# A change to a kernel

A Trainium2 kernel in raw Bass. Each change is traced through the code before it is run; then its result is given, and at the end why.

## The inputs

From the reference program:

~~~python
D_MODEL = 1024
BATCH = 1
SEQ = 256
DEPTH = 2
GRID_W = 64
CTX_LEN = 256
HEAD_DIM = 64
ROPE_BASE = 10000.0
EPS = 1e-6
NEG_INF = -1e30
ATTN_SCALE = HEAD_DIM ** -0.5
Q_BLOCK = 128
CHUNK = 128
A_GROUPS = 4
A_GROUP_DIM = 128
A_WIDTH = A_GROUPS * A_GROUP_DIM
B_HEADS = 4
B_QK_WIDTH = 2 * B_HEADS * HEAD_DIM
B_V_DIM = 2 * HEAD_DIM
B_V_WIDTH = B_HEADS * B_V_DIM
KV_START = 2 * A_WIDTH + B_QK_WIDTH
EVEN_IN = 2 * A_WIDTH + 2 * B_QK_WIDTH + B_V_WIDTH
EVEN_OUT = A_WIDTH + B_V_WIDTH
C_HEADS = 16
C_KV_HEADS = 4
C_GROUP = C_HEADS // C_KV_HEADS
WINDOW = 128
C_Q_WIDTH = C_HEADS * HEAD_DIM
C_KV_WIDTH = C_KV_HEADS * HEAD_DIM
C_IN = C_Q_WIDTH + 2 * C_KV_WIDTH
FFN_HIDDEN = ((8 * D_MODEL + 3 * 256 - 1) // (3 * 256)) * 256
N_EVEN = (DEPTH + 1) // 2
N_ODD = DEPTH // 2
CHUNK_2 = 64
SWA_HEADS = 8
SWA_KV_HEADS = 2
SWA_GROUP = SWA_HEADS // SWA_KV_HEADS
SWA_WINDOW = 128
SWA_WIN_CHUNKS = (SWA_WINDOW + CHUNK_2 - 1) // CHUNK_2
RWKV_HEADS = 4
RWKV_W_RANK = 64
def setup_inputs(seed=0):
    out = dict(first_inputs(seed))
    for name, value in second_inputs(seed + 1).items():
        if name != "x":
            out[name + "_2"] = value
    return out
def setup_inputs(seed=0):
    import zlib
    import numpy as np
    out = dict(_drawn_inputs(seed))
    spreads = {}
    factors = {'norm1_g': 4.962,
     'norm2_g': 4.889,
     'sgu_b': 2.839,
     'diff_lq1': 8.0,
     'diff_lk1': 2.965,
     'diff_lq2': 2.913,
     'diff_subln_g': 6.918,
     'odd_sink': 8.0,
     'swa_sinks_2': 8.0,
     'rwkv_w_up_2': 4.546,
     'rwkv_a0_2': 8.0,
     'rwkv_k_k_2': 6.424,
     'rwkv_k_a_2': 4.824,
     'rwkv_gn_g_2': 5.117,
     'rwkv_gn_b_2': 8.0,
     'gate_bias_2': 4.828,
     'router_b_2': 5.618}
    for name, (base, spread) in spreads.items():
        noise = np.random.default_rng([zlib.crc32(name.encode()), seed]).standard_normal(out[name].shape)
        drawn = base * np.exp(spread * noise) if base else spread * noise
        out[name] = __import__('jax').numpy.asarray(drawn.astype(out[name].dtype))
    for name, factor in factors.items():
        out[name] = (out[name] * factor).astype(out[name].dtype)
    return out
~~~

## The kernel

This version passes the check below. Parts that the changes do not touch are left out, as marked.

~~~python
from contextlib import ExitStack
from itertools import product
import numpy as np
import concourse.bass as bass
from concourse import mybir
F32 = mybir.dt.float32
F32R = mybir.dt.float32r
U32 = mybir.dt.uint32
ALU = mybir.AluOpType
ACT = mybir.ActivationFunctionType
AX_X = mybir.AxisListType.X
P = 128
D = 1024
KD = D // P
T = 256
TC = 256
TT = T + TC
# ... lines 18 to 24 left out
TILES = [(k, rank, 1 if kind is HALF else n, kind) for k, (rank, kinds) in enumerate(ROUNDS) for n, kind in enumerate(kinds)]
# ... lines 26 to 37 left out
AHEAD = 4
# ... lines 39 to 64 left out
    at, out = 0, {}
# ... lines 66 to 69 left out
PO, NPAR = offsets(PARAM_COLS)
CO, NCON = offsets(CONST_COLS)
# ... lines 72 to 77 left out
def constants():
# ... lines 79 to 88 left out
    half = j % 32 < 16
# ... lines 90 to 112 left out
    low = (r // 2 == c64 // 2) & (r > c64)
    high = (r // 2 == c64 // 2) & (r < c64)
    put("inv0", -low.astype(np.float32))
    put("inv0t", -high.astype(np.float32))
# ... lines 117 to 121 left out
    return c
GROUP = 4
ADA_GROUPS = 24
ADA_FIRST = 4
# ... lines 126 to 132 stand in the diff
MERGED = 8
LEVEL_GATES = 4
LEVELS_OPEN = 2 * KD - 3
SCAN_OPEN, SCAN_FIRST, SCAN_NEXT, SCAN_MID = (4, 4), 0, 1, 2
TAIL_GATES = (5, 6, 21)
STEPS = 16
def mixer_fill():
# ... lines 140 to 144 left out
    gate(sum(SWA_OPEN) + STEPS // 2 * PAIR_FILL + sum(SWA_TAIL))
# ... lines 146 to 150 left out
    gate(FOX_OPEN + STEPS // 2 * PAIR_FILL + sum(FOX_TAIL))
# ... lines 152 to 162 left out
    gate(sum(SCAN_OPEN) + SCAN_FIRST + 3 * SCAN_NEXT + 4 * SCAN_MID + sum(TAIL_GATES))
    branch(KD)
    assert sum(n for kind, n in order if kind == "gate") == len(PAIRS) * KD
    assert sum(n for kind, n in order if kind == "branch") == len(PAIRS)
# ... lines 167 to 183 left out
    def tiles(name, idx, cols, k=KD, row=0, width=P):
# ... lines 185 to 189 left out
        for kk in range(KD):
# ... lines 191 to 196 left out
        for kk in range(KD):
# ... lines 198 to 200 left out
        for kk in range(KD):
# ... lines 202 to 224 left out
    for half in range(2):
# ... lines 226 to 234 left out
    for half in range(2):
# ... lines 236 to 242 left out
        for kk in range(KD):
# ... lines 244 to 246 left out
        for kk in range(KD):
# ... lines 248 to 278 left out
def build(nc, stream, experts, params, consts, xin, final_rows, out):
    with ExitStack() as ctx:
        def sb(name, *shape, dt=F32):
            return ctx.enter_context(nc.sbuf_tensor(name, [P, *shape], dt))
        def sem(name):
            return ctx.enter_context(nc.semaphore(name))
# ... lines 285 to 288 left out
        with ExitStack() as weighing:
            weighing.enter_context(nc.sbuf_tensor("under_slots", [P, (RING + 2 * SPLIT) * CHUNK * P], F32))
            YEH = weighing.enter_context(nc.sbuf_tensor("YEH", [P, 2, D], F32R))
            YEL = weighing.enter_context(nc.sbuf_tensor("YEL", [P, 2, D], F32R))
        with ExitStack() as late:
            late.enter_context(nc.sbuf_tensor("under_late", [P, (RING + 2 * SPLIT) * CHUNK * P + KD * TT + NPAR + CO["rot"][0]], F32))
# ... lines 295 to 297 left out
        with ExitStack() as rounding:
            rounding.enter_context(nc.sbuf_tensor("under_rounded", [P, (RING + 2 * SPLIT) * CHUNK * P], F32))
            XR = rounding.enter_context(nc.sbuf_tensor("XR", [P, KD, TT], F32R))
        with ExitStack() as spare:
            spare.enter_context(nc.sbuf_tensor("under_x_low_more", [P, (RING + 2 * SPLIT) * CHUNK * P + KD * TT + X_MORE_AT], F32))
            X_LOW_MORE = spare.enter_context(nc.sbuf_tensor("X_LOW_MORE", [P, KD - X_LOW_TILES, T], F32R))
        with ExitStack() as second:
            second.enter_context(nc.sbuf_tensor("under_x_low", [P, (RING + 2 * SPLIT) * CHUNK * P + KD * TT + NPAR + X_LOW_AT], F32))
# ... lines 306 to 315 left out
        with ExitStack() as feed_forward:
            def ffb(name, *shape, dt=F32):
                return feed_forward.enter_context(nc.sbuf_tensor(name, [P, *shape], dt))
# ... lines 319 to 322 left out
        with ExitStack() as projecting:
            PH = projecting.enter_context(nc.sbuf_tensor("PH", [P, KD, TT], F32R))
            projecting.enter_context(nc.sbuf_tensor("gap0", [P, 4096], F32))
            CL = projecting.enter_context(nc.sbuf_tensor("CL", [P, KD, TT], F32R))
            CH1 = projecting.enter_context(nc.sbuf_tensor("CH1", [P, KD, T], F32R))
            PL = projecting.enter_context(nc.sbuf_tensor("PL", [P, KD, TT], F32R))
        with ExitStack() as routing:
            def rtb(name, *shape, dt=F32):
                return routing.enter_context(nc.sbuf_tensor(name, [P, *shape], dt))
            WHE, WLE = rtb("WHE", PAIR_SPLIT, 2 * CHUNK * P, dt=F32R), rtb("WLE", PAIR_SPLIT, 2 * CHUNK * P, dt=F32R)
            XTH, XTL = rtb("XTH", 2, D, dt=F32R), rtb("XTL", 2, D, dt=F32R)
            rtb("apart_xe", 48)
            XEH, XEL = rtb("XEH", KD, 2, P, dt=F32R), rtb("XEL", KD, 2, P, dt=F32R)
            rtb("apart_he", 16)
            HEH, HEL = rtb("HEH", 2, FH, P, dt=F32R), rtb("HEL", 2, FH, P, dt=F32R)
# ... lines 338 to 349 left out
        with ExitStack() as ending:
            ending.enter_context(nc.sbuf_tensor("under_tokens", [P, 2 * KD * TT], F32))
# ... lines 352 to 355 left out
        PHN, PLN, CLN = narrow(PH), narrow(PL), narrow(CL)
        EARLY_HI, EARLY_LO = (buffer[:, :, NARROW:NARROW + T + 2] for buffer in (AH, AL))
        SHIFT_COL, GAIN_COL = T, T + 1
        A = sb("A", KD, TT)
        S = sb("S", SCR)
        bank = [ctx.enter_context(nc.psum_tensor(f"bank{i}", [P, 512], F32)) for i in range(8)]
        NORM, ADA = bank[6], bank[7]
        FIRST_NORM = bank[5]
# ... lines 364 to 371 stand in the diff
            return par[:, lo + a:(hi if b is None else lo + b)]
        def cn(name, a=0, b=None):
            lo, hi = CO[name]
            return con[:, lo + a:(hi if b is None else lo + b)]
# ... lines 376 to 384 left out
        def small(at, n):
            return smalls[:, at:at + n]
# ... lines 387 to 407 left out
        ident, sel8 = cn("ident"), cn("sel8").rearrange("p (e c) -> p e c", e=8)
        SQM = view(18432 - 4096, KD, TT)
# ... lines 410 to 412 left out
        ET = view(AT + 3072, 2, 512)
        mx, nm, sm, es, rc, r2 = (small(4 * n, 4) for n in range(6))
        nsink = small(24, 32)
# ... lines 416 to 421 stand in the diff
        VT = view(14336, 4, TT)
        ST6 = view(AT, 16, 6)
        MV2 = view(AT + 96, 16, 2)
# ... lines 425 to 520 left out
        ada_row, ada_copied = sem("ada_row"), sem("ada_copied")
# ... lines 522 to 530 left out
        at_s, at_m, at_e, at_n = sem("att_scores"), sem("att_max"), sem("att_exp"), sem("att_normed")
        at_t, at_tv, at_o, at_out = sem("att_turned"), sem("att_turned_copy"), sem("att_pv"), sem("att_out")
        lam_sum, lam_exp = sem("lam_sum"), sem("lam_exp")
        gelu_v, v_var, v_root, v_normed = sem("gelu_v"), sem("v_var"), sem("v_root"), sem("v_normed")
        ready = sem("ready")
        gate_mm, gate_kept, gate_used = sem("gate_mm"), sem("gate_kept"), sem("gate_used")
# ... lines 537 to 543 stand in the diff
        router_kept = sem("router_kept")
        router_clear = sem("router_clear")
        route_mm, route_tables, slot_kept = sem("route_mm"), sem("route_tables"), sem("slot_kept")
        mask_ready, ranked, ranks_ready = sem("mask_ready"), sem("ranked"), sem("ranks_ready")
# ... lines 548 to 562 left out
        def unit(q, k, nk, mask, sink, vals, dst, last=True, bias=None, half=None):
            return dict(q=q, k=k, nk=nk, mask=mask, sink=sink, vals=vals, dst=dst, last=last, bias=bias, half=half)
        def units_even():
            us = []
            for h in range(4):
                for half in range(2):
                    k0 = half * T
                    for qt in range(2):
                        q0 = half * T + qt * P
                        for s in range(2):
                            b = s * HD
                            us.append(unit(Q0[b:b + HD, h, q0:q0 + P], K0[b:b + HD, h, k0:TT], TT - k0, None, None,
                                           [VV[:, t, h * P:(h + 1) * P] for t in range(2 * half, 4)],
                                           CAT0[:, 4 + h, q0:q0 + P], last=s == 1))
# ... lines 577 to 626 left out
        def _(sp):
# ... lines 628 to 632 left out
            def gate_fetched(g):
                if g in (0, PREP_ENDS[0], PREP_ENDS[1]):
                    sp.wait_ge(h_hi, PREP_PLACES[(0, PREP_ENDS[0], PREP_ENDS[1]).index(g)][4])
# ... lines 636 to 711 left out
        def _(pe):
# ... lines 713 to 742 left out
            def split_tile(o, hi, lo, k, fresh=False, hidden=False):
                for kk in range(k):
                    if fresh:
# ... lines 746 to 749 left out
                    c = slice(n % CHUNK * P, (n % CHUNK + 1) * P)
# ... lines 751 to 756 left out
                        ins.then_inc(split_begun, 1)
                    read_signal(pe.matmul(o, wh, lo(kk), start=False, stop=False))
                    ins = pe.matmul(o, wl, hi(kk), start=False, stop=kk == k - 1)
# ... lines 760 to 768 stand in the diff
                    pe.wait_ge(w_taken, s - st["gated"] + 1)
                    for t, (o, tt) in enumerate(zip(units, tts)):
                        wh, wl = (W[:, s % SPLIT, t * P:(t + 1) * P] for W in (WH, WL))
                        ins = pe.matmul(o, wh, hi(kk, tt), start=kk == 0, stop=False)
                        if t == 0:
                            ins.then_inc(split_begun, 1)
                        read_signal(pe.matmul(o, wh, lo(kk, tt), start=False, stop=False))
                        ins = pe.matmul(o, wl, hi(kk, tt), start=False, stop=kk == KD - 1)
                        if kk == KD - 1:
                            ins.then_inc(gemm_done, 1)
                    st["n"] += CHUNK
                    st["s"] += 1
            def early_group(ni):
                width = T if early_shift(ni) is None else T + 2
                units = [unit_begin()[:, 0:width] for _ in range(GROUP)]
                for kk in range(KD):
# ... lines 785 to 787 left out
                    for t, o in enumerate(units):
                        wh, wl = (W[:, s % SPLIT, t * P:(t + 1) * P] for W in (WH, WL))
                        hi, lo = EARLY_HI[:, kk, 0:width], early_lo_of(ni)[:, kk, 0:width]
# ... lines 791 to 793 left out
                        read_signal(pe.matmul(o, wh, lo, start=False, stop=False))
# ... lines 795 to 800 left out
                for tile_ in range(GROUP, EARLY_TILES):
                    early_tile(ni, unit_begin()[:, 0:width], width, tile_ == EARLY_TILES - 1)
            def early_tile(ni, o, width, last):
                for kk in range(KD):
# ... lines 805 to 810 left out
                    hi, lo = EARLY_HI[:, kk, 0:width], early_lo_of(ni)[:, kk, 0:width]
# ... lines 812 to 814 left out
                    read_signal(pe.matmul(o, wh, lo, start=False, stop=False))
                    ins = pe.matmul(o, wl, hi, start=False, stop=kk == KD - 1)
                    if last and kk < KD - 1:
# ... lines 818 to 840 left out
            def projection_group(*tts, apart=False):
                hi, lo = (PHN, PLN) if apart else (PH, PL)
                split_group(tts, lambda kk, tt: hi[:, kk, 0:tt], lambda kk, tt: lo[:, kk, 0:tt])
                st["alo"] += KD
            def projection(tt, m=P, fresh=False, apart=False):
                hi, lo = (PHN, PLN) if apart else (PH, PL)
# ... lines 847 to 854 stand in the diff
                norm_end(ni, tt)
            def split_tok_tiles(tiles, n, apart=False):
                hi, lo = (PHN, PLN) if apart else (PH, PL)
                units = [unit_begin()[:, 0:n * P] for _ in range(tiles)]
                for kk in range(KD):
# ... lines 860 to 864 left out
                    for t, o in enumerate(units):
                        tok = slice(t * P, (t + 1) * P)
# ... lines 867 to 869 left out
                        pe.matmul(o, lo[:, kk, tok], wh, start=False, stop=False)
# ... lines 871 to 879 left out
            def ada_quad(rows, g, h):
                lo, hi = next(b for b in ADA_BATCHES if b[0] <= g < b[1])
                gi, last = g - lo, g == hi - 1
                for q in range(4):
# ... lines 884 to 887 left out
                    ins = pe.matmul(rows[32 * q:32 * q + 8, :], cs[:, at:at + 8], w, start=gi == 0 and h == 0,
                                    stop=last and h == 1)
                    if kk < KD - 1 or not last:
# ... lines 891 to 894 left out
            def ada_turn(row):
                b = st["ada"]
                lo, hi = ADA_BATCHES[b]
                pe.wait_ge(ada_copied, b + 1)
# ... lines 899 to 955 left out
            def attention(us, kind, early, late=None):
# ... lines 957 to 976 left out
                for p in range(pairs + 2):
# ... lines 978 to 980 left out
                    if 1 <= p <= pairs:
                        if kind != "odd":
                            pe.wait_ge(at_n, a0 + 2 * p)
                            if p >= 2:
                                pe.wait_ge(at_tv, t0 + p - 1)
                        for s in (2 * p - 2, 2 * p - 1):
# ... lines 987 to 989 left out
                            if kind == "odd":
                                pe.wait_ge(at_n, a0 + s + 1)
# ... lines 992 to 1044 left out
            def branches(n):
                for p in range(st["p"], st["p"] + n):
                    i, j = PAIRS[p]
                    chunk, at, last = branch_place(st["layer"], p)
# ... lines 1049 to 1144 left out
            def back_to_tokens(k, halves=(0, 1)):
                for half in halves:
                    for i, _, kind in sides(k):
                        pe.wait_ge(e_yl, down_count(k, half, i))
                        for t in range(2):
                            o, last = bank[4 + 2 * half + t], i == len(TILES) - 1
# ... lines 1151 to 1201 left out
            def token_unit(k, p, q, kks):
                s, w = split_pair(p) % PAIR_SPLIT, 2 * unit_width(q)
                for kk in kks:
                    if k == 0 and q == 0:
                        pe.wait_ge(t_xl, kk + 1)
                    hi, lo = token_rows(XEH, kk), token_rows(XEL, kk)
# ... lines 1208 to 1247 left out
            def expert_round(k):
                hosted = HOSTED.get(k)
                for r in range(TILE_PAIRS):
                    p = TILE_PAIRS * k + r
                    q = min(r // 4, UNITS - 1)
                    if r == 0:
# ... lines 1254 to 1259 left out
                        if HALF in ROUNDS[k][1]:
                            pe.wait_ge(e_xb, sum(HALF in kinds for _, kinds in ROUNDS[:k + 1]))
# ... lines 1262 to 1313 left out
            def ffn_part(tt, ni=None, early=None):
# ... lines 1315 to 1319 left out
                for f in range(FH):
                    if f >= 2 if early is None else f >= EARLY_TILES // 2:
                        for half in range(2):
                            split_tile(unit_begin()[:, 0:tt], lambda kk: ah[:, kk, 0:tt], lambda kk: al[:, kk, 0:tt], KD,
                                       fresh=early is not None and f == EARLY_TILES // 2 and half == 0)
# ... lines 1325 to 1348 left out
            for j in range(GROUP, 12):
                projection(TT)
                pe.wait_ge(gemm_free, tile_unit(j - GROUP) + 1)
# ... lines 1352 to 1355 left out
            for t in range(4):
                b = unit_begin()
                for g in range(4):
                    mm(b[:, g * P:(g + 1) * P], VG[:, t, g * P:(g + 1) * P], pr("sgu_w", g * P, (g + 1) * P),
# ... lines 1360 to 1372 stand in the diff
            def ada_early(p):
                ada_slot(2 * p)
            def ada_late(p):
                ada_slot(2 * p + 1)
            def ada_odd(t):
# ... lines 1378 to 1380 left out
                if i == 8:
                    pe.wait_ge(ada_copied, len(ADA_BATCHES) - 1)
                ada_quad(ROWS_ODD, ADA_EVEN + i // 2, i % 2)
            def ada_odd_early(p):
# ... lines 1385 to 1401 stand in the diff
            for j in range(GROUP, 10 + GROUP):
                if j < 10:
                    projection(T)
                pe.wait_ge(gemm_free, u_q + tile_unit(j - GROUP) + 1)
                dup_unit(cn("rot"), kq_tile(j - GROUP)[:, 0:T], T)
# ... lines 1407 to 1412 left out
            pe.wait_ge(ada_copied, len(ADA_BATCHES))
# ... lines 1414 to 1416 left out
            out_projection(CH1, CLN, T, 3)
            ffn(2, T, 4, early=3)
            for l in range(2):
                early_group(4 + 2 * l)
                for j in range(EARLY_TILES, 22):
                    projection(T, fresh=j == EARLY_TILES, apart=True)
# ... lines 1423 to 1579 left out
        def _(act):
            st = dict(u=0, a=0, t=0, g=0, tmp=0, c=0, h=0, ada=0, p=0, pair=0, early=0)
            def f(o, i, fn, **kw):
                return nc.scalar.activation(o, i, fn, **kw)
            def copy_rows(rows, row):
                act.wait_ge(ada_row, st["ada"] + 1)
                f(row[:, :], rows[:, :], ACT.Copy).then_inc(ada_copied, 1)
# ... lines 1587 to 1601 left out
            def early_norm(ni, high, bias, eps, begin, limits):
# ... lines 1603 to 1624 left out
                for j in range(KD):
# ... lines 1626 to 1630 left out
                    if bias is None:
                        f(high[:, j, 0:T], X[:, j, 0:T], ACT.Copy).then_inc(n_a, 1)
                    else:
                        f(high[:, j, 0:T], SQ[:, j, 0:T], ACT.Identity, bias=bias(j, 0)).then_inc(n_a, 1)
# ... lines 1635 to 1637 left out
            def norm_root(ni, tt, eps):
                act.wait_ge(n_mm, ni + 1)
                if early_root(ni):
                    f(token_root[:, 0:tt // P], NORM[:, 0:tt // P], ACT.Sqrt, bias=eps).then_inc(n_root, 1)
                    return
                f(RS[:, 0:tt], (NORM if ni else FIRST_NORM)[:, 0:tt], ACT.Sqrt, bias=eps).then_inc(n_root, 1)
# ... lines 1644 to 1656 left out
            def x_written(ni, bias):
                for j in range(KD):
                    act.wait_ge(n_x, KD * ni + j + 1)
                    f(X[:, j, 0:T], SQ[:, j, 0:T], ACT.Identity, bias=bias(j, 0)).then_inc(n_out, 1)
                    if ni == 7:
                        f(token_rows(XEH, j), SQ[:, j, 0:T], ACT.Identity, bias=bias(j, 0)).then_inc(t_xh, 1)
            def attention(us, kind, gates_at=None):
# ... lines 1664 to 1677 left out
                for s in range(len(us)):
                    u, a, p = us[s], a0 + s, s // 2
                    act.wait_ge(at_m, a + 1)
                    if s >= 4:
                        if us[s - 4]["last"]:
                            act.wait_ge(at_t, t0 + (s - 3 if kind == "odd" else p - 1))
                        else:
                            act.wait_ge(at_n, a - 2)
                    src = bank[s % 4][:, 0:u["nk"]] if u["mask"] is None else SM[:, a % 2, 0:u["nk"]]
                    c = slice(a % 4, a % 4 + 1)
                    ins = f(E[:, a % 4, 0:u["nk"]], src, ACT.Exp, bias=nm[:, c], scale=SCALE, accum_out=sm[:, c])
                    if u["sink"] is not None:
                        ins = f(es[:, c], SINK(u["sink"]), ACT.Exp, bias=nm[:, c])
# ... lines 1691 to 1700 left out
                    if kind == "even":
                        if s == 3:
                            f(PH[:, 0:4, :], CAT0[:, 0:4, :], ACT.Copy).then_inc(a_hi, 1)
                        if s % 12 == 11:
# ... lines 1705 to 1714 stand in the diff
                if kind == "odd":
                    copy_rows(ROWS_ODD, ROWM1)
                if kind == "even":
# ... lines 1718 to 1723 left out
            def diff_part(n):
                return n // 2, slice(n % 2 * T, (n % 2 + 1) * T)
            def diff_square(n):
# ... lines 1727 to 1736 stand in the diff
                f(PH[:, 4 + h, cols], CAT0[:, 4 + h, cols], ACT.Copy).then_inc(a_hi, 1)
            def gates(l, n):
                for p in range(st["p"], st["p"] + n):
# ... lines 1740 to 1744 left out
                    f(gate_slot(p), bank[6 + g % 2][:, 0:T], ACT.Tanh, scale=0.5,
                      bias=pr(f"gate_b_{l}", i * KD + j, i * KD + j + 1)).then_inc(gate_kept, 1)
# ... lines 1747 to 1761 left out
            def project_limits(k):
                return [PROJ_START[k] + max(KD, 2 * (j + 1)) + AHEAD for j in range(KD)]
            def down_limits(c0):
                return [c0 + down_chunks(j) + AHEAD for j in range(KD)]
            def ffn_part(c0, tt, last, between, early):
                u0 = st["u"]
                for q in range(FH):
                    u = u0 + 2 * q
                    high_to(c0 + gate_chunks(q) + AHEAD)
                    if early and q < EARLY_TILES // 2:
                        high_to(c0 + gate_chunks(EARLY_TILES // 2) + AHEAD + q + 1)
                    if early and q < EARLY_TILES // 2:
                        act.wait_ge(early_gate, st["early"] + q + 1)
                        f(TMP[:, q % 2, 0:T], TMP[:, q % 2, 0:T], ACT.Silu, bias=shifts_of[:, 4 * q:4 * q + 1]).then_inc(act_tmp, 1)
# ... lines 1776 to 1878 left out
            def experts():
# ... lines 1880 to 1884 left out
                f(small(160, 1), pr("eps6"), ACT.Sqrt)
                for t in range(2):
                    act.wait_ge(z_var, t + 1)
                    f(ROOT[:, t:t + 1], MOMENTS[:, t, 1:2], ACT.Sqrt, bias=pr("eps5_scaled")).then_inc(z_root, 1)
# ... lines 1889 to 1893 left out
            f(small(160, 1), pr("eps6"), ACT.Sqrt)
# ... lines 1895 to 1897 left out
            norm_root(0, TT, pr("eps6"))
            copy_rows(ROWS_EVEN, ROWM)
            st["c"] = PROJ_START[0]
            high_to(PROJ_START[0] + AHEAD)
            norm_written(0, TT, PH, norm_sh(0, 0))
# ... lines 1903 to 1912 left out
            f(VRS, VRS, ACT.Sqrt, bias=pr("eps6")).then_inc(v_root, 1)
            act.wait_ge(lam_sum, 1)
            f(lam[:, 2:4], lam[:, 0:2], ACT.Exp).then_inc(lam_exp, 1)
            st["u"] = 20
# ... lines 1917 to 1926 stand in the diff
            tail = ffn(0, 2, TT)
            parts_stored(0)
            norm(2, TT, PH, norm_sh(1, 0), pr("eps6"), **tail)
# ... lines 1930 to 1934 left out
            high_to(PROJ_START[3] + AHEAD)
# ... lines 1936 to 1938 left out
            early_norm(3, AHN, norm_sh(1, 1), pr("eps6"), begin=st["u"], limits=project_limits(3))
# ... lines 1940 to 1942 left out
            early_norm(4, PHN, None, pr("eps6"), **tail)
            for l in range(2):
# ... lines 1945 to 1953 left out
                f(FC[0:4, 3, :], FC[0:4, 3, :], ACT.Ln, bias=1.0).then_inc(fox_ln, 1)
# ... lines 1955 to 1964 left out
                f(KNORM, KNORM, ACT.Sqrt).then_inc(rw_given, 1)
# ... lines 1966 to 1974 left out
                f(YS, YS, ACT.Sqrt, bias=pr("epsgn")).then_inc(rw_given, 1)
# ... lines 1976 to 1986 left out
                def between(q):
                    if q == 1:
                        x_written(5, lambda j, s: pr("ln1b_0", j, j + 1))
# ... lines 1990 to 1998 left out
        def _(dve):
            V = nc.vector
            st = dict(u=0, a=0, g=0, tmp=0, chain=0, c=0, h=0, p=0, pair=0)
            def link(ins):
                st["chain"] += 1
                ins.then_inc(dve_chain, 1)
                dve.wait_ge(dve_chain, st["chain"])
# ... lines 2006 to 2016 left out
            def mark(semaphore, before=None):
# ... lines 2018 to 2021 left out
                V.memset(small(140 + slot, 1), 0.0).then_inc(semaphore, 1)
# ... lines 2023 to 2157 left out
            def projections(k, outs, limit, ni=None, tt=T, taken=0):
                end, done = PROJ_START[k] + taken, 0
                st["c"] = max(st["c"], end)
                for d, chunks, put in outs:
                    end += chunks
                    low_to(min(PROJ_START[k] + limit, end + AHEAD))
# ... lines 2164 to 2175 left out
            def input_low(high, low, src, n0):
                for j in range(KD):
                    dve.wait_ge(a_hi, n0 + j + 1)
                    V.tensor_tensor(low[:, j, 0:T], src[:, j, 0:T], high[:, j, 0:T].bitcast(F32),
                                    ALU.subtract).then_inc(a_lo, 1)
            def grouped(j):
                return KD if j == 0 else 0 if j < GROUP else 2
            def tok(dsts, chunks):
                return [(d, chunks if i == 0 else 0, None) for i, d in enumerate(dsts)]
            def rope(q, j):
                b = take()[:, 0:T]
                dve.wait_ge(gemm_free, st["u"] - 1)
# ... lines 2188 to 2198 stand in the diff
                dve.wait_ge(a_hi, 1 + n + 1)
                ins = V.tensor_tensor(CL[:, 4 + h, cols], CAT0[:, 4 + h, cols], PH[:, 4 + h, cols].bitcast(F32), ALU.subtract)
                if n % 2:
                    ins.then_inc(a_lo, 1)
            def attention(us, kind):
                diff, pairs = kind == "even", len(us) // 2
                a0, g0 = st["a"], st["g"]
                def normalise(s):
                    u, a = us[s], a0 + s
                    c = slice(a % 4, a % 4 + 1)
                    e = E[:, a % 4, 0:u["nk"]]
                    dve.wait_ge(at_e, a + 1)
# ... lines 2211 to 2223 stand in the diff
                for s in range(len(us)):
                    if diff:
                        if s == 6:
# ... lines 2227 to 2236 stand in the diff
                    dve.wait_ge(at_s, a + 1)
                    if s >= 2:
                        dve.wait_ge(at_e, a - 1)
# ... lines 2240 to 2243 left out
                        link(V.reduce_max(mx[:, c], b, AX_X))
                    if u["sink"] is not None:
                        V.tensor_scalar(nm[:, c], mx[:, c], -SCALE, nsink[:, u["sink"]:u["sink"] + 1],
# ... lines 2247 to 2258 stand in the diff
            def branches(l, n):
                for p in range(st["p"], st["p"] + n):
                    i, j = PAIRS[p]
                    b, kept = take()[:, 0:T], gate_slot(p)
                    dve.wait_ge(gate_kept, l * len(PAIRS) + p + 1)
                    if i == 0:
                        free(V.scalar_tensor_tensor(ACC[:, j, :], kept, 1.0, b, ALU.add, ALU.mult))
                        V.memset(small(161 + KD * l + j, 1), 0.0).then_inc(gate_used, 1)
# ... lines 2267 to 2275 left out
            def low_to(upto):
                while st["c"] < min(upto, CHUNKS):
                    c, s = st["c"], split_index(st["c"])
                    dve.wait_ge(w_hi, s - gates_before(c) + 1)
                    V.tensor_tensor(WL[:, s % SPLIT, :], ring[:, c % RING, :], WH[:, s % SPLIT, :].bitcast(F32),
                                    ALU.subtract).then_inc(w_taken, 1)
                    for g in preps_of(c):
                        dve.wait_ge(prep_hi, g + 1)
                        V.tensor_tensor(prep_low(g).bitcast(F32R), prep_low(g), prep_high(g), ALU.subtract).then_inc(prep_lo, 1)
                    st["c"] += 1
# ... lines 2286 to 2335 left out
            def tokens_low(n):
# ... lines 2337 to 2339 left out
                low, high = (by_halves(x[:, n // 2, at]) for x in (XTL, XTH))
                V.tensor_tensor(low, token_sum(n // 2, n % 2), high.bitcast(F32), ALU.subtract).then_inc(xt_lo, 1)
# ... lines 2342 to 2380 left out
            def token_low(k, q):
                dve.wait_ge(t_hh, UNITS * k + q + 1)
                for n in range(unit_width(q) // P):
                    high = HEH[:, :, 2 * q + n, :].bitcast(F32)
# ... lines 2385 to 2613 left out
            def modulation(l, lo, hi):
# ... lines 2615 to 2617 left out
                bias = pr(f"ada_b{l}", lo, hi).unsqueeze(2).broadcast_to([P, hi - lo, 2])
# ... lines 2619 to 2655 left out
            link(V.memset(small(159, 1), 0.0))
            low_to(PROJ_START[0] + 38)
# ... lines 2658 to 2661 left out
            low_to(PROJ_START[0] + 40)
            ll = pr("lqk").rearrange("p (a b) -> p a b", a=4)
            V.tensor_tensor_reduce(SQM[:, 7, 0:64], ll[:, 0, :], ll[:, 1, :], 1.0, 0.0, ALU.mult, ALU.add, lam[:, 0:1])
            V.tensor_tensor_reduce(SQM[:, 7, 64:128], ll[:, 2, :], ll[:, 3, :], 1.0, 0.0, ALU.mult, ALU.add,
                                   lam[:, 1:2]).then_inc(lam_sum, 1)
            dve.wait_ge(v_root, 1)
            link(V.reciprocal(VRS, VRS))
# ... lines 2669 to 2675 left out
            link(V.tensor_tensor(lam[:, 5:6], lam[:, 3:4], lam[:, 2:3], ALU.subtract))
            link(V.tensor_scalar(lam[:, 4:5], lam[:, 5:6], -LAM_INIT, None, ALU.add))
            link(V.tensor_scalar(lam[:, 6:7], pr("subln"), 1.0 - LAM_INIT, None, ALU.mult))
            copy_units([VV[:, t, :] for t in range(4)])
            sgub = pr("sgu_b").rearrange("p (g c) -> p g c", g=4)
            for t in range(4):
                b = take()[:, :].rearrange("p (g c) -> p g c", g=4)
                link(V.tensor_tensor(CAT0[:, 0:4, t * P:(t + 1) * P], b, sgub, ALU.add))
                free(V.tensor_tensor(CAT0[:, 0:4, t * P:(t + 1) * P], CAT0[:, 0:4, t * P:(t + 1) * P],
                                     U0[:, :, t * P:(t + 1) * P], ALU.mult))
            settled()
            go()
# ... lines 2688 to 2698 stand in the diff
            link(gains(0, 1, "n2g"))
            projections(1, [(X[:, j, :], grouped(j), lambda d, b, j=j: residual_parts(j, b, TT, lambda j, s: mod[:, 0, 16 + j, s:s + 1]))
                            for j in range(KD)], 16 + AHEAD, 1, TT)
# ... lines 2702 to 2707 left out
            norm(2, TT, lambda j, s: modg[:, 2, j, s:s + 1], lambda j, s: mod[:, 1, j, s:s + 1], PH, PL)
            link(V.tensor_scalar(nsink[:, 0:16], pr("odd_sink"), -1.0, None, ALU.mult))
            low_to(PROJ_START[2] + KD + AHEAD)
            copy_units([kq_tile(j) for j in range(GROUP)])
            for j in range(GROUP, 10 + GROUP):
                if j < 10:
                    low_to(PROJ_START[2] + 2 * (j + 1) + AHEAD)
                    copy_units([kq_tile(j)])
                rope(kq_tile(j - GROUP)[:, 0:T], j - GROUP)
# ... lines 2717 to 2725 left out
            low_to(PROJ_START[3] + AHEAD)
# ... lines 2727 to 2730 left out
            projections(3, [(X[:, j, 0:T], grouped(j), lambda d, b, j=j: residual_parts(j, b, T, lambda j, s: mod[:, 1, 16 + j, s:s + 1]))
                            for j in range(KD)], 16 + AHEAD, 3, T)
            settled()
            early_norm(3, lambda j, s: modg[:, 3, j, s:s + 1], lambda j, s: mod[:, 1, 24 + j, s:s + 1], AHN, ALN,
                       FFN_START[2] + AHEAD, early_hidden_tiles(range(2)))
# ... lines 2736 to 2988 left out
EARLY_TILES = 6
# ... lines 2990 to 3005 left out
FFN_START, PROJ_START = stream_plan()[1:]
# ... lines 3007 to 3018 left out
assert sum(count for _, _, count, _, _ in PREP_PLACES) == len(GATES_OF_ALL)
# ... lines 3020 to 3036 left out
    return sum(n not in GATES_OF_ALL for n in range(c % RING, c + 1, RING))
# ... lines 3038 to 3066 left out
    return sum(tiles_of(n) for n in range(k))
# ... lines 3068 to 3107 left out
    at = TILE_PAIRS * rounds.index(k)
# ... lines 3109 to 3123 left out
def kernel(**inputs):
# ... lines 3125 to 3145 left out
    def put(name, v):
        lo, hi = PO[name]
# ... lines 3148 to 3168 left out
    for l in range(2):
# ... lines 3170 to 3177 left out
        lo, hi = PO[f"fbias_{l}"]
# ... lines 3179 to 3193 left out
~~~

## The check

Each version is built for the chip and then run in the instruction-level simulator with its race detector on. The run must end, and the outputs must be finite and agree with the reference within bounds. A version can fail by a data race, a semaphore race, a deadlock, NaN or inf, wrong values, a read of memory that it has not written, or a refusal by the build. The simulator fills memory that was never written with NaN and refuses most reads of bytes that still belong to an earlier tile.

## Change 1, to the kernel above

~~~diff
--- before.py
+++ after.py
@@ -126,7 +126,7 @@
 ADA_BATCHES = ((0, 4), (4, 8), (8, 12), (12, 16), (16, 20), (20, 24))
 ADA_EVEN = 16
 ADA_SLOTS = (0, 1, 2, 4, 5, 6, 8, 9, 13, 14, 15, 16, 18, 19, 20, 21, 25, 26, 27, 28, 30, 31, 32, 33)
-DIFF_SLOTS = (9, 13, 17, 21, 25, 29)
+HEAD_MEANS, HEAD_SPREAD = (13, 21, 29), (16, 18, 24, 26, 32, 34)
 PAIRS = [(i, j) for i in (0, 2, 3, 1) for j in range(KD)]
 PAIR_FILL, SWA_TAIL, FOX_TAIL = 4, (5, 4), (6, 6)
 SWA_OPEN, FOX_OPEN = (3, 4), 4
@@ -364,8 +364,10 @@
         ROWS_EVEN, ROWS_ODD = bank[6], bank[7]
         def ada_col(g):
             return (96 + T if g >= 12 else 0) + 2 * CHUNK * (g % 12)
-        def DIFF(n):
-            return bank[7][:, 96:96 + T] if n < 6 else bank[n - 6][:, 0:T]
+        def HEAD_MEAN(h):
+            return bank[7][:, 448:452] if h < 3 else bank[1][:, 0:4]
+        def HEAD_ROOT(n):
+            return bank[7][:, 96:96 + T] if n < 6 else bank[0][:, (n - 6) * T:(n - 5) * T]
         MEAN = bank[7]
         def pr(name, a=0, b=None):
             lo, hi = PO[name]
@@ -416,6 +418,7 @@
         lam = small(60, 8)
         cs = small(177, 8 * KD + 6)
         token_root = small(252, 4)
+        sum_square, head_root = small(270, 16), small(286, 4)
         shifts_of = small(256, 2 * EARLY_TILES)
         Q0, K0, U0, VG, VV = (view(2048 * n, 4, TT) for n in range(5))
         CAT0 = view(10240, KD, TT)
@@ -537,7 +540,7 @@
         prep_hi, prep_lo = sem("gate_weight_hi"), sem("gate_weight_lo")
         x_highs = sem("x_highs")
         diff_sq, diff_mean, diff_root = sem("diff_sq"), sem("diff_mean"), sem("diff_root")
-        diff_normed = sem("diff_normed")
+        diff_diag, diff_spread, diff_normed = sem("diff_diag"), sem("diff_spread"), sem("diff_normed")
         fox_pre, fox_e, fox_ln = sem("fox_pre"), sem("fox_exp"), sem("fox_log")
         rw_low, rw_asked, rw_given = sem("rw_low"), sem("rw_asked"), sem("rw_given")
         top_v, top_e = sem("top_v"), sem("top_e")
@@ -760,9 +763,11 @@
                     st["n"] += 1
                     st["s"] += n % CHUNK == CHUNK - 1
                 ins.then_inc(gemm_done, 1)
-            def split_group(tts, hi, lo, fresh=True):
+            def split_group(tts, hi, lo, fresh=True, between=None):
                 units = [unit_begin()[:, 0:tt] for tt in tts]
                 for kk in range(KD):
+                    if between is not None:
+                        between(kk)
                     if fresh:
                         pe.wait_ge(a_lo, st["alo"] + kk + 1)
                     n, s = st["n"], st["s"]
@@ -847,8 +852,8 @@
                 split_tile(unit_begin()[0:m, 0:tt], lambda kk: hi[:, kk, 0:tt], lambda kk: lo[:, kk, 0:tt], KD, fresh)
                 if fresh:
                     st["alo"] += KD
-            def out_projection(high, low, tt, ni):
-                split_group((tt,) * GROUP, lambda kk, n: high[:, kk, 0:n], lambda kk, n: low[:, kk, 0:n])
+            def out_projection(high, low, tt, ni, between=None):
+                split_group((tt,) * GROUP, lambda kk, n: high[:, kk, 0:n], lambda kk, n: low[:, kk, 0:n], between=between)
                 st["alo"] += KD
                 for j in range(GROUP, KD):
                     split_tile(unit_begin()[:, 0:tt], lambda kk: high[:, kk, 0:tt], lambda kk: low[:, kk, 0:tt], KD)
@@ -1360,13 +1365,16 @@
                        True, True, g == 3)
             ready_wait()
             def ada_slot(t):
-                b, r = divmod(t, 12)
-                if r == 1 and b or t == 35:
-                    if t > DIFF_SLOTS[0]:
-                        pe.wait_ge(diff_root, sum(d < t for d in DIFF_SLOTS))
+                if t == 25:
+                    pe.wait_ge(ada_copied, st["ada"] + 1)
+                if t in (13, 28, 35):
+                    if t > 13:
+                        pe.wait_ge(diff_normed, sum(d < t for d in HEAD_SPREAD))
                     ada_turn(ROWM)
-                if t in DIFF_SLOTS:
-                    diff_square_mean(DIFF_SLOTS.index(t))
+                if t in HEAD_MEANS:
+                    head_means(HEAD_MEANS.index(t))
+                if t in HEAD_SPREAD:
+                    head_spread(HEAD_SPREAD.index(t))
                 if t in ADA_SLOTS:
                     n = ADA_SLOTS.index(t)
                     ada_quad(ROWS_EVEN, ADA_FIRST + n // 2, n % 2)
@@ -1385,17 +1393,33 @@
                 ada_odd(2 * p)
             def ada_odd_late(p):
                 ada_odd(2 * p + 1)
-            def diff_square_mean(n):
-                pe.wait_ge(diff_sq, n + 1)
-                if 0 < n < 6:
-                    pe.wait_ge(diff_root, n)
-                pe.matmul(DIFF(n), cn("mean_e"), SQM[:, n // 2, n % 2 * T:(n % 2 + 1) * T],
-                          start=True, stop=True).then_inc(diff_mean, 1)
+            def head_means(h):
+                pe.wait_ge(diff_sq, 2 * h + 2)
+                if 0 < h < 3:
+                    pe.wait_ge(diff_normed, 2 * h)
+                for t in range(4):
+                    ins = pe.matmul(HEAD_MEAN(h)[:, t:t + 1], SQM[:, h, t * P:(t + 1) * P], cn("mean_e", 0, 1),
+                                    start=True, stop=True)
+                ins.then_inc(diff_mean, 1)
+            def head_spread(n):
+                h, half = divmod(n, 2)
+                pe.wait_ge(diff_diag, h + 1)
+                if half and n < 6:
+                    pe.wait_ge(diff_normed, n)
+                for t in range(2):
+                    at = half * T + t * P
+                    ins = pe.matmul(HEAD_ROOT(n)[:, t * P:(t + 1) * P], cn("mean_e"), SQM[:, 4 + h, at:at + P],
+                                    start=True, stop=True)
+                ins.then_inc(diff_spread, 1)
+            def last_head(kk):
+                if kk == 1:
+                    head_means(3)
+                if kk == 4:
+                    head_spread(6)
+                    head_spread(7)
             attention(units_even(), "even", ada_early, ada_late)
             whole_end()
-            for n in (6, 7):
-                diff_square_mean(n)
-            out_projection(PH, CL, TT, 1)
+            out_projection(PH, CL, TT, 1, last_head)
             ffn(2, TT, 2)
             u_q = st["u"]
             projection_group(TT, TT, T, T)
@@ -1705,10 +1729,10 @@
                             copy_rows(ROWS_EVEN, ROWM)
                         if s % 4 == 0 and s >= 8:
                             diff_square((s - 8) // 4)
-                        if s in DIFF_SLOTS:
-                            diff_sqrt(DIFF_SLOTS.index(s))
-                        if s % 4 == 0 and s >= 12:
-                            diff_high((s - 12) // 4)
+                        if s in HEAD_MEANS:
+                            head_roots(HEAD_MEANS.index(s))
+                        if s >= 18 and s % 8 in (2, 4):
+                            diff_high((s - 18) // 8 * 2 + (s % 8 == 4))
                 if kind == "odd":
                     turned_copy(len(us) - 2)
                 turned_copy(len(us) - 1)
@@ -1727,10 +1751,12 @@
                 h, cols = diff_part(n)
                 act.wait_ge(at_out, 2 * (n + 1))
                 f(SQM[:, h, cols], CAT0[:, 4 + h, cols], ACT.Square).then_inc(diff_sq, 1)
-            def diff_sqrt(n):
-                h, cols = diff_part(n)
-                act.wait_ge(diff_mean, n + 1)
-                f(SQM[:, 4 + h, cols], DIFF(n), ACT.Sqrt, bias=pr("eps6")).then_inc(diff_root, 1)
+            def head_roots(h):
+                act.wait_ge(diff_mean, h + 1)
+                for t in range(4):
+                    ins = f(head_root[:, t:t + 1], HEAD_MEAN(h)[:, t:t + 1], ACT.Sqrt,
+                            bias=sum_square[:, 4 * h + t:4 * h + t + 1])
+                ins.then_inc(diff_root, 1)
             def diff_high(n):
                 h, cols = diff_part(n)
                 act.wait_ge(diff_normed, n + 1)
@@ -1917,10 +1943,12 @@
             attention(units_even(), "even")
             st["c"] = PROJ_START[1]
             high_to(PROJ_START[1] + AHEAD)
-            for n in (6, 7):
-                diff_square(n)
-                diff_sqrt(n)
-                diff_high(n - 1)
+            diff_square(6)
+            diff_high(4)
+            diff_square(7)
+            diff_high(5)
+            head_roots(3)
+            diff_high(6)
             diff_high(7)
             norm(1, TT, AH, norm_sh(0, 1), pr("eps6"), begin=20 + 8 + 4, limits=project_limits(1))
             st["u"] = 40
@@ -2188,11 +2216,17 @@
                 link(V.tensor_tensor(RT1[:, 0, :], b, cn("sin"), ALU.mult))
                 link(V.tensor_tensor(RT1[:, 1, :], q, cn("cos"), ALU.mult))
                 free(V.tensor_tensor(q, RT1[:, 0, :], RT1[:, 1, :], ALU.add))
+            def head_diagonals(h):
+                dve.wait_ge(diff_root, h + 1)
+                link(V.reciprocal(head_root, head_root))
+                for t in range(4):
+                    ins = V.tensor_scalar(SQM[:, 4 + h, t * P:(t + 1) * P], ident, head_root[:, t:t + 1], float(P),
+                                          ALU.mult, ALU.mult)
+                ins.then_inc(diff_diag, 1)
             def diff_norm(n):
                 h, cols = n // 2, slice(n % 2 * T, (n % 2 + 1) * T)
-                dve.wait_ge(diff_root, n + 1)
-                link(V.reciprocal(SQM[:, 4 + h, cols], SQM[:, 4 + h, cols]))
-                V.scalar_tensor_tensor(CAT0[:, 4 + h, cols], CAT0[:, 4 + h, cols], lam[:, 6:7], SQM[:, 4 + h, cols],
+                dve.wait_ge(diff_spread, n + 1)
+                V.scalar_tensor_tensor(CAT0[:, 4 + h, cols], CAT0[:, 4 + h, cols], lam[:, 6:7], HEAD_ROOT(n),
                                        ALU.mult, ALU.mult).then_inc(diff_normed, 1)
             def diff_low(n):
                 h, cols = n // 2, slice(n % 2 * T, (n % 2 + 1) * T)
@@ -2211,13 +2245,14 @@
                     if u["sink"] is not None:
                         link(V.tensor_tensor(sm[:, c], sm[:, c], es[:, c], ALU.add))
                     link(V.reciprocal(rc[:, c], sm[:, c]))
-                    if not diff or not u["last"]:
+                    if not diff:
                         V.tensor_scalar(e, e, rc[:, c], None, ALU.mult).then_inc(at_n, 1)
                     else:
-                        link(V.tensor_tensor(r2[:, c], rc[:, c], lam[:, 4:5], ALU.mult))
-                        dve.wait_ge(at_n, a)
+                        d = slice((a - 1) % 4, (a - 1) % 4 + 1)
+                        link(V.scalar_tensor_tensor(r2[:, c], rc[:, c], lam[:, 4:5], sm[:, d], ALU.mult, ALU.mult))
+                        V.scalar_tensor_tensor(sum_square[:, s // 2:s // 2 + 1], sm[:, d], 1e-6, sm[:, d], ALU.mult, ALU.mult)
                         V.scalar_tensor_tensor(e, e, r2[:, c], E[:, (a - 1) % 4, 0:u["nk"]],
-                                               ALU.mult, ALU.add).then_inc(at_n, 1)
+                                               ALU.mult, ALU.add).then_inc(at_n, 2)
                 def copy_out(p):
                     dve.wait_ge(at_o, g0 + p + 1)
                     V.tensor_copy(us[2 * p + 1]["dst"], pv_bank(kind)[:, 0:P]).then_inc(at_out, 1)
@@ -2227,10 +2262,12 @@
                             dve.wait_ge(a_hi, 1)
                             V.tensor_tensor(CL[:, 0:4, :], CAT0[:, 0:4, :], PH[:, 0:4, :].bitcast(F32),
                                             ALU.subtract).then_inc(a_lo, 4)
-                        if s % 4 == 3 and s >= 11:
-                            diff_norm((s - 11) // 4)
-                        if s % 4 == 1 and s >= 13:
-                            diff_low((s - 13) // 4)
+                        if s >= 15 and s % 8 == 7:
+                            head_diagonals((s - 15) // 8)
+                        if s >= 17 and s % 8 in (1, 3):
+                            diff_norm((s - 17) // 8 * 2 + (s % 8 == 3))
+                        if s >= 21 and s % 8 in (5, 7):
+                            diff_low((s - 21) // 8 * 2 + (s % 8 == 7))
                     u, a = us[s], a0 + s
                     c = slice(a % 4, a % 4 + 1)
                     b = bank[s % 4][:, 0:u["nk"]]
@@ -2247,12 +2284,16 @@
                                         ALU.mult, ALU.min).then_inc(at_m, 1)
                     else:
                         V.tensor_scalar(nm[:, c], mx[:, c], -SCALE, None, ALU.mult).then_inc(at_m, 1)
-                    if s:
+                    if s and (not diff or s % 2 == 0):
                         normalise(s - 1)
                     if s >= 5 and s % 2:
                         copy_out((s - 5) // 2)
                 normalise(len(us) - 1)
+                if diff:
+                    diff_norm(4)
                 copy_out(pairs - 2)
+                if diff:
+                    diff_norm(5)
                 copy_out(pairs - 1)
                 st["a"] += len(us)
                 st["g"] += pairs
@@ -2688,11 +2729,13 @@
             attention(units_even(), "even")
             st["c"] = PROJ_START[1]
             low_to(PROJ_START[1] + 2)
+            diff_low(4)
             diff_low(5)
+            head_diagonals(3)
+            low_to(PROJ_START[1] + AHEAD)
             diff_norm(6)
-            low_to(PROJ_START[1] + AHEAD)
+            diff_norm(7)
             diff_low(6)
-            diff_norm(7)
             diff_low(7)
             dve.wait_ge(ada_done, 2)
             modulation(0, 16, 48)
~~~

### Trace

1. The hunks, in order.
- `HEAD_MEANS`, `HEAD_SPREAD` replace `DIFF_SLOTS`.
- `HEAD_MEAN(h)` is bank[7] columns 448:452 (h<3) or bank[1] 0:4. `HEAD_ROOT(n)` is bank[7] 96:352 (n<6) or bank[0] halves.
- `sum_square` = small(270,16), `head_root` = small(286,4).
- New semaphores `diff_diag`, `diff_spread`.
- `split_group`, `out_projection` gain a `between` hook.
- `ada_slot`: new turn slots, waits on `ada_copied`, `diff_normed`.
- PE `head_means`, `head_spread`, `last_head`.
- ScalarE: slots, `head_roots`, tail order.
- VectorE: `head_diagonals`, `diff_norm` reads PSUM, `normalise` once per pair with `at_n` +2, slots, tail.

2. Smalls and shapes. `shifts_of` covers 256:268, `sum_square` 270:286, `head_root` 286:290: no overlap. The width of `smalls` is left out. `head_means` is lhsT [128,128] by rhs [128,1], out [128,1]; 4 heads x 2 x 2 x 2 = 32 units, 16 pairs, so `s // 2` runs 0..15 and fits. `diff_norm` has one PSUM tensor input, which is legal.

3. Arithmetic. New row: e1 + e2·lam·sm1/sm2, which is the old row times sm1. RMS of the scaled row needs eps·sm1², which is `sum_square`. Unit index 8h+4half+2qt+s gives pair 4h+2half+qt = 4h+t, the bias column in `head_roots`. `head_spread` sums mean_e (1/128 by its use as a mean) times diag(128/root), giving 1/root per token on all partitions. The values agree.

4. `at_n` counts. `normalise` runs at even loop s=2,4,..,30 on unit s-1, and once in the tail on unit 31: values 2,4,..,32. PE waits `a0 + 2 * p`: met by pair p-1. ScalarE waits `at_n >= a - 2` when `us[s - 4]` is not last, so s even: s=4 waits 2, s=30 waits 28, all even values, each reached exactly when a0 is 0 for this first call. That increment is the instruction that reads E slots s-4 and s-3. The removed `dve.wait_ge(at_n, a)` guarded a VectorE write that no longer exists; `at_e >= a+1` covers both exps.

5. New reads of `sm[:, d]`. ScalarE overwrites `sm` slot (a-1)%4 at unit a+3, after `at_n >= a+1`, the increment of the last instruction of that `normalise`. The `r2` instruction is linked. The `sum_square` instruction has no link and no increment; it precedes the incrementing one on VectorE's strict FIFO queue, so the cross-engine order rests on that later increment. Its reader `head_roots(h)` waits `diff_mean`, after `diff_sq` 2h+2, after `at_out` 4h+4, from a later VectorE copy. Ordered the same way.

6. Deadlock walk, head 0. PE slot t is `ada_early(p)`=2p, `ada_late(p)`=2p+1. ScalarE `diff_square(1)` at s=12 needs `at_out` 4: `copy_out(3)` at VectorE s=11. PE t=13 `head_means(0)` waits `diff_sq` 2; ScalarE s=12 needs scores of pair 6, and where the hooks sit in the pair loop is left out. ScalarE s=13 `head_roots(0)`; VectorE s=15 `head_diagonals(0)`; PE t=16 spread 0; VectorE s=17 `diff_norm(0)`; PE t=18 spread 1 waits `diff_normed` 1; VectorE s=19 norm 1; ScalarE highs at s=18, 20. VectorE's hook at s=17 precedes its max of unit 17 and needs only PE t=16, whose wait (VectorE s=15 top) needs ScalarE s=13. No cycle. Heads 1, 2 repeat at +8. Head 2: diagonals s=31, spreads t=32, 34, norms 4, 5 in the tail. PE's loop has p up to 17, so t=32..35 exist. t=34 waits `diff_normed` 5 = `diff_norm(4)`, before `copy_out(14)`. t=35 waits 6 = `diff_norm(5)`, which needs spread 5 at t=34 and follows `copy_out(14)` only. Closed.

7. `a_hi` order: first copy, then `diff_high` 0,1 (s=18,20), 2,3 (26,28), 4..7 in the tail; `diff_low(n)` waits n+2, at s=21,23,29,31 and tail. `a_lo` reaches 4+h+1 with head h. `last_head(1)` and `(4)` run before the `a_lo` wait for kk=7, which needs norms 6, 7. The counts match.

8. PSUM bank 7, ScalarE against VectorE and TensorE. The Trainium skill, page "PSUM — Partial Sum Buffer", states that two engines on one bank and quadrant collide even at disjoint columns and even read against read. `head_means(h)` waits `diff_normed` 2h; `head_spread(2h)` follows `diff_diag`, after `diff_root`; `head_spread(odd)` waits the previous norm. These close. Is `ada_turn`'s write kept from ScalarE's read in `head_roots`? t=13: turn precedes `head_means(0)`. t=28 waits `diff_normed` 4, after roots 1, and precedes `head_means(2)` at 29. t=35 waits 6. Closed.

9. The reader of `ada_turn`'s output is `modulation`, after `ada_done` 2, past the attention, at columns given by `ada_col`. g<12: 0..96. g>=12: 352 + 8·(g%12) if CHUNK is 4 (96/12 = 8 per group agrees with the constant 96), to 448. `HEAD_MEAN` at 448:452 is clear of both. `start=True` clears bits, not data.

10. Moved turns and bank 6. Turns were at 13, 25, 35, now 13, 28, 35. Batches: slots 0..9, 13..21, 25..33. At t=25 the new batch overwrites `ROWS_EVEN`; `ada_copied >= st["ada"]+1` guards it, the same value the turn waits. ScalarE copies at s%12==11: 11, 23; 35 is out of range, so the third copy is after the loop. `ROWM` is then rewritten by that third copy: it waits `ada_row`, raised at t=33, after the turn at 28 in PE order. The second copy at s=23 follows turn 13 likewise. Sound.

11. Tail, banks 0 and 1. `head_means(3)` writes bank[1] and spreads 6, 7 write bank[0] inside `split_group`, whose four units are open. Which banks `unit_begin` gives is left out; the old code used banks 0 and 1 with VectorE-free readers just before the group, with no wait on `diff_root`, so the group's four units avoid them. Spread 7 writes bank 0 while `diff_norm(6)` reads it? `head_spread(6)` increments `diff_spread` to 7, then `head_spread(7)` issues at once: `if half and n < 6` skips the wait. VectorE `diff_norm(6)` waits only `diff_spread >= 7` and reads bank[0] 0:256 while TensorE writes bank[0] 256:512, all 128 partitions. Nothing orders the pair: spread 7 waits `diff_diag` 4 only, and the norm does not wait for 8. The old code put n=6 and n=7 in different banks. Disjoint columns, same bank and quadrants: the collision of step 8.

12. Remaining places. SQM[:,7] scratch of the `tensor_tensor_reduce` is long finished. `head_root` rewrite by `head_roots(h+1)` follows `diff_normed` 2h+2 for h<2; for h=3 it follows `at_out` 16, after diagonals 2. Closed.

13. Weighing. Counts, values and liveness hold. Step 11 leaves a TensorE write and a VectorE read of bank 0 unordered on the printed lines; `low_to(PROJ_START[1] + AHEAD)` before `diff_norm(6)` waits on ScalarE's `w_hi`, which shows no dependence on spread 7. The doubt is whether the detector flags disjoint columns of one bank. Forecast: a data race, a PSUM bank conflict on bank 0.

Verdict before the run: it fails with a data race (chance of passing: 35 in 100).

### Result

The version failed with a data race.

~~~text
PsumBankConflict: PSUM bank conflict (core 0): DVE READ(bank0) and the earlier PE WRITE(bank0) both use PSUM bank 0, partitions 0-31, and nothing orders them: the earlier instruction is PE instruction #857 and engine DVE is only synchronized with PE instructions through #855.
Prior Instruction I-6177 :  PE Matmult out=[dt.float32@bank0_set+384:[[512, 128], [1, 128]]] in=[dt.float32@S_set+18304:[[23040, 128], [1, 128]], dt.float32@con_set+264:[[6032, 128], [1, 128]]] start_tensor_calc=True stop_tensor_calc=True tile_size=(128, 128) tile_position=(0, 0)  update:S[diff_spread]++1
Current Instruction I-27779 : DVE TensorScalarPtr wait:S[diff_spread]>=7 out=[dt.float32@S_set+13824:[[23040, 128], [1, 256]]] in=[dt.float32@S_set+13824:[[23040, 128], [1, 256]], dt.float32@smalls_set+66:[[304, 128], [1, 1]], dt.float32@bank0_set:[[512, 128], [1, 256]]] op0=AluOpType.mult reverse0=False op1=AluOpType.mult reverse1=False apply_transpose=False is_tensor_scalar_addr=False is_scalar_tensor_tensor=True is_tensor_tensor_scan=False negate_second_output=False  update:S[diff_normed]++1
~~~

## Trying a fix

Step 11 found this: PE #857, writing `bank0_set+384`, is the second matmul of `head_spread(7)`. The DVE instruction, released at `diff_spread` 7, is `diff_norm(6)`. Both norms sharing bank 0 must wait for count 8; a PE wait between the spreads would also serve, but needlessly splits them.

~~~diff
--- before.py
+++ after.py
@@ -2226,5 +2226,5 @@
             def diff_norm(n):
                 h, cols = n // 2, slice(n % 2 * T, (n % 2 + 1) * T)
-                dve.wait_ge(diff_spread, n + 1)
+                dve.wait_ge(diff_spread, n + 1 if n < 6 else 8)
                 V.scalar_tensor_tensor(CAT0[:, 4 + h, cols], CAT0[:, 4 + h, cols], lam[:, 6:7], HEAD_ROOT(n),
                                        ALU.mult, ALU.mult).then_inc(diff_normed, 1)
~~~

Count 8 comes from the last matmul of `head_spread(7)`, so both bank 0 reads follow all four writes. `last_head(4)` issues the two spreads together without waiting for a norm, so no cycle arises. Later PE uses of bank 0 likely follow the `a_lo` waits at `kk` 6 and 7, behind both norms. Heads 0 to 2 keep their `diff_normed` waits. The remaining risk is a hidden fault in left-out lines, such as the banks of the open group. Chance of passing: 82 in 100.

The patched version passed the check.

The pass confirms that count 8 puts both halves of `bank[0]` behind the last spread, and that no deadlock follows. It was not run on a chip. The patch cures the fault with a real ordering and gives up the overlap of `diff_norm(6)` with `head_spread(7)`. Placing `HEAD_ROOT(7)` in `bank[1]` could keep that overlap, but no run tested it. The forecast's remarks on later units and the open group's banks rest on left-out lines. Of the two `a_lo` waits that it names, only the one at `kk` 7 is behind both norms: `diff_low(5)`, which VectorE runs before them, raises the count for `kk` 6.

## Why change 1 failed

The deciding rule stands in the message and in the Trainium skill, page "PSUM — Partial Sum Buffer": two engines on one bank and quadrant collide even at disjoint columns. Before the change, `DIFF(6)` and `DIFF(7)` lay in banks 0 and 1, and ScalarE read them. By that page, a chip on which the two accesses overlap raises `PSUM_COLLISION` and the read can return wrong data.

The trace in hindsight. Step 11 decided the case, and step 8 supplied its rule.

The result settles the doubt of step 13: the detector flags disjoint columns of one bank. The message also prints the width of `smalls`, left open in step 2, as 304, so 286:290 fits.

Left-out lines carried the hook positions in step 6, the value of `CHUNK` in step 9, the third `copy_rows` in step 10 and the banks of `unit_begin` in step 11. The patched version keeps all of these, and the simulator accepts them.

To carry over. When a change packs two matmul outputs into one PSUM bank, check that a reader of either part is ordered against every access of another engine to that bank and quadrant, reads included, not only against the write of its own columns. Check above all the tail cases, where a condition such as `n < 6` drops a wait.
